# A change to a kernel

A Trainium2 kernel in raw Bass. Each change is traced through the code before it is run; then its result is given, and at the end why.

## The inputs

From the reference program:

~~~python
D_MODEL = 2048
BATCH = 1
SEQ = 256
DEPTH = 1
MIX_WIDTH = D_MODEL
GDN_WIDTH = MIX_WIDTH // 2
GDN_HEAD_DIM = 128
GDN_HEADS = GDN_WIDTH // GDN_HEAD_DIM
GDN_CHUNK = 64
CONV_WIDTH = 4
RG_WIDTH = MIX_WIDTH - GDN_WIDTH
RG_BLOCKS = 8
RG_BLOCK_DIM = RG_WIDTH // RG_BLOCKS
LRU_C = 8.0
N_GROUPS = 4
EXPERTS_PER_GROUP = 8
N_EXPERTS = N_GROUPS * EXPERTS_PER_GROUP
TOP_K = 2
EXPERT_FF = D_MODEL // 4
NORM_EPS = 1e-6
IN_COLS = 4 * GDN_WIDTH + 2 * GDN_HEADS + 2 * RG_WIDTH
kernel_name = "hymba_gdn_rglru_hmoe_block"
~~~

The reference program's inputs, by name, type and shape:

~~~text
x: float32 [1, 256, 2048]
norm_mix_w: float32 [1, 2048]
w_in: float32 [1, 2048, 6160]
gdn_conv_w: float32 [1, 4, 3072]
gdn_a_log: float32 [1, 8]
gdn_dt_bias: float32 [1, 8]
gdn_norm_w: float32 [1, 128]
rg_conv_w: float32 [1, 4, 1024]
rg_conv_b: float32 [1, 1024]
rg_w_rgate: float32 [1, 8, 128, 128]
rg_b_rgate: float32 [1, 1024]
rg_w_igate: float32 [1, 8, 128, 128]
rg_b_igate: float32 [1, 1024]
rg_lambda: float32 [1, 1024]
rg_norm_w: float32 [1, 1024]
w_out: float32 [1, 2048, 2048]
norm_ffn_w: float32 [1, 2048]
router_w_group: float32 [1, 2048, 4]
router_b_group: float32 [1, 4]
router_w_expert: float32 [1, 2048, 32]
router_b_expert: float32 [1, 32]
expert_w1: float32 [1, 32, 2048, 512]
expert_w3: float32 [1, 32, 2048, 512]
expert_w2: float32 [1, 32, 512, 2048]
norm_final_w: float32 [2048]
~~~

## The kernel

This version passes the check below. Parts that the changes do not touch are left out, as marked.

~~~python
from contextlib import ExitStack
import numpy as np
import concourse.bass as bass
from concourse import mybir
# ... lines 5 to 10 stand in the diff
AX = mybir.AxisListType
P = 128
D = 2048
T = 256
NT = T // P
KD = D // P
NH = 8
HD = 128
CH = 64
# ... lines 20 to 22 left out
NG = 4
EG = 8
NE = NG * EG
FF = 512
FC = FF // P
SLOTS = 64
# ... lines 29 to 34 stand in the diff
QSCALE = float(HD) ** -0.5
GELU_C = 0.044715
# ... lines 37 to 42 stand in the diff
C_LV = C_MS + P
C_TRI = C_LV + LEVELS * P
C_ONE = C_TRI + P
C_IO = C_ONE + P
C_GRP = C_IO + SLOTS
C_SEL = C_GRP + NE
C_END = C_SEL + 16
# ... lines 50 to 79 left out
        self.eng, self.sem, self.base, self.n = eng, sem, 0, 0
# ... lines 81 to 95 left out
def build(nc, ins, out, slots=SLOTS):
    (x, norm_mix_w, w_in, gdn_conv_w, gdn_a_log, gdn_dt_bias, gdn_norm_w, rg_conv_w, rg_conv_b, rg_w_rgate,
     rg_b_rgate, rg_w_igate, rg_b_igate, rg_lambda, rg_norm_w, w_out, norm_ffn_w, router_w_group,
     router_b_group, router_w_expert, router_b_expert, expert_w1, expert_w3, expert_w2, norm_final_w, const) = ins
    with ExitStack() as ctx:
        def sb(name, shape, dt=F32):
            return ctx.enter_context(nc.sbuf_tensor(name, shape, dt))
# ... lines 103 to 111 stand in the diff
        mixT = sb("mixT", [P, KD, T])
        cst = sb("cst", [P, C_END])
        ye = sb("ye", [P, 2, 1024])
        misc = sb("misc", [P, 2688])
        class Region:
            def __init__(self, ap, size):
                self.ap, self.size, self.at = ap, size, 0
            def take(self, *dims):
                n = int(np.prod(dims))
                a = self.ap[:, self.at:self.at + n]
                self.at += n
                assert self.at <= self.size, (self.at, self.size)
                if len(dims) == 1:
                    return a
                names = "abcd"[:len(dims)]
                return a.rearrange(f"p ({' '.join(names)}) -> p {' '.join(names)}", **dict(zip(names, dims)))
# ... lines 128 to 172 left out
        stat = sb("stat", [P, 8])
        rows = sb("rows", [16, 2, T])
        rsel = sb("rsel", [16, 2, T])
        xn = mixT[:, :, :].rearrange("p (t k) i -> p t (k i)", t=NT)
        R0 = Region(fw[:, RING * PIECE:], 6144)
        junk = R0.take(D)
        wba = R0.take(KD, 16)
        vec = R0.take(2, P)
        bar = R0.take(12, T)
        tkn = R0.take(4, NT, 16)
        lamt = R0.take(6, NH)
# ... lines 184 to 192 stand in the diff
        yg = R4.take(T)
        junk1 = R4.take(P)
        og = R4.take(T)
        R4.at = 0
        lg = R4.take(NT, 8)
        le = R4.take(NT, NE)
        lm = R4.take(NT, NE)
        oh = R4.take(2, NT, NE)
# ... lines 201 to 203 left out
        gts = R4.take(NT, 8)
        slot = R4.take(NT, NE + 2)
        gate = R4.take(NT, NE)
# ... lines 207 to 225 stand in the diff
        s_cst = sem("s_cst")
        s_x = sem("s_x")
        s_vec = sem("s_vec")
        s_wba = sem("s_wba")
        s_win = [sem(f"s_win{b}") for b in range(RING)]
# ... lines 231 to 239 left out
        s_wfin = sem("s_wfin")
# ... lines 241 to 303 left out
        s_mix = sem("s_mix")
        l_dve = sem("l_dve")
        l_act = sem("l_act")
# ... lines 307 to 321 stand in the diff
        s_gex = sem("s_gex")
        s_route = sem("s_route")
        s_oh = sem("s_oh")
        s_rank = sem("s_rank")
        s_nr = sem("s_nr")
        s_ew = [sem(f"s_ew{b}") for b in range(6)]
# ... lines 328 to 334 stand in the diff
        s_add = [sem("s_add0"), sem("s_add1")]
        s_xeA = sem("s_xeA")
        s_xeD = sem("s_xeD")
        s_H = sem("s_H")
        s_hs = sem("s_hs")
        s_HT = sem("s_HT")
        s_eth = sem("s_eth")
        s_g = sem("s_g")
        s_Y = sem("s_Y")
        s_yeA = sem("s_yeA")
        s_yeD = sem("s_yeD")
# ... lines 346 to 355 left out
        CAP = slots
        @block.sync
        def _(sp):
            sp.dma_start(xn, x_v).then_inc(s_x, 16)
            sp.dma_start(cst[:, :], const).then_inc(s_cst, 16)
# ... lines 361 to 370 left out
            for to, of in rv:
                sp.dma_start(to, of).then_inc(s_vec, 16)
            sp.dma_start(wba, w_in_v[:, :, 4 * GW:4 * GW + 2 * NH]).then_inc(s_wba, 16)
            sp.wait_ge(s_init, 1)
            sp.dma_start(par16[8:16, 0:1], gdn_a_log.rearrange("a h -> h a")).then_inc(s_alog, 16)
            sp.dma_start(par16[8:16, 1:2], gdn_dt_bias.rearrange("a h -> h a")).then_inc(s_alog, 16)
            def slot_free(g):
                sp.wait_ge(s_restD, g - RING + 1)
                sp.wait_ge(s_restP, g - RING + 1)
            def load_block(h, b):
                sp.dma_start(raw[:, b % RING].rearrange("p (k n) -> p k n", k=KD),
                             w_in_v[:, :, bass.ds(h * P + BLOCK_COL[b], P)]).then_inc(s_win[b % RING], 16)
            def load_rg(h):
                sp.dma_start(rgw[:, 0, :], rg_w_rgate[0, h]).then_inc(s_rgw, 16)
                sp.dma_start(rgw[:, 1, :], rg_w_igate[0, h]).then_inc(s_rgw, 16)
# ... lines 386 to 390 left out
            with sp.Fori(1, NH) as h:
# ... lines 392 to 394 left out
                sp.wait_ge(s_rgmm, h)
                load_rg(h)
            for m, (n, c) in enumerate(WOUT):
                slot_free(NH * 6 + m)
                sp.dma_start(raw[:, m % RING].rearrange("p (k n) -> p k n", k=4),
                             w_out_v[:, c * 4:c * 4 + 4, n * 512:(n + 1) * 512]).then_inc(s_win[m % RING], 16)
                if m == RING - 1:
                    sp.wait_ge(s_prm, 1)
                    sp.dma_start(x2, x_v).then_inc(s_x2r, 16)
                    sp.dma_start(rw[:, :, 0:NG], router_w_group[0].rearrange("(k p) n -> p k n", p=P)).then_inc(s_rw, 16)
# ... lines 405 to 413 stand in the diff
                    src = (expert_w1, expert_w3)[which][0, e].rearrange("(p c k) n -> p c (k n)", p=P, c=2)[:, half]
                else:
                    src = expert_w2[0, e].rearrange("(p c k) n -> p c (k n)", p=P, c=2)[:, which]
                sp.dma_start(ewp[piece], src).then_inc(s_ew[piece], 16)
            sp.wait_ge(s_mixL, 3)
            sp.wait_ge(s_mixLP, 2)
            load_expert(0, 0)
            load_expert(0, 1)
# ... lines 422 to 428 stand in the diff
                with sp.Fori(1, NE) as e:
                    for piece in range(6):
                        sp.wait_ge(s_ed, (r * NE + e - 1) * 6 + piece + 1)
                        load_expert(e, piece)
                with sp.If(r + 1 < rounds):
                    for piece in range(6):
# ... lines 435 to 440 stand in the diff
            sp.wait_ge(s_out, 16 * NT)
        @block.tensor
        def _(pe):
            def mm(o, l, r, start, stop):
                return nc.tensor.matmul(o, l, r, start=start, stop=stop, skip_group_check=True)
            def tr(o, i, n=P):
                return nc.tensor.transpose(o, i, ident[0:n, 0:n])
# ... lines 448 to 450 left out
            tr(bank[7][:, 96:201], vec[0:105, 1, :], 105).then_inc(s_vecT, 1)
# ... lines 452 to 484 left out
            def begin(h):
# ... lines 486 to 495 left out
                mm(bank[5][:, T:], rgw[:, 1, :], xc, True, True).then_inc(s_rgmm, 1)
# ... lines 497 to 499 left out
            def heads(h, fill, lead):
# ... lines 501 to 538 left out
                for c in range(NC):
                    t, lo = c // 2, c % 2 * CH
# ... lines 541 to 558 left out
            def square_sums(h):
                pe.wait_ge(s_sq, h * 2 + 2)
                mm(bank[4][:, :], ones, sq.rearrange("p a b -> p (a b)"), True, True).then_inc(s_nss, 1)
# ... lines 562 to 638 left out
            for m in range(10, 16):
# ... lines 640 to 642 left out
                if n and not second:
                    transposes(n - 1)
                if n and second:
# ... lines 646 to 691 stand in the diff
                            for which in range(2):
                                l = mm(bank[2][which * 64:which * 64 + 64, :],
                                       xT[:, half * 8 + k, j * SLOTS:(j + 1) * SLOTS],
                                       ewp[half * 2 + which].rearrange("p (k n) -> p k n", n=FF)[:, k, :],
                                       half == 0 and k == 0, half == 1 and k == KD // 2 - 1)
                                if k == KD // 2 - 1:
                                    l.then_inc(s_ed, 1)
                    pe.wait_ge(s_hs, e + 1)
                    for k in range(FC):
# ... lines 701 to 733 stand in the diff
            act.wait_ge(s_x, 16)
            act.wait_ge(s_init, 1)
            for t in range(NT):
                link(act.activation(junk, xn[:, t], ACT.Square, accum_out=stat[:, t:t + 1]))
            act.activation(stat[:, 2:4], stat[:, 0:2], ACT.Sqrt, scale=1.0 / D, bias=eps_c[:, 0:1]).then_inc(s_xss, 1)
            act.wait_ge(s_par, 1)
            for k2 in range(1, KD // 2, 2):
                act.wait_ge(s_xT, k2 + 1)
                for k in range(2):
                    l = act.activation(hT[:, 2 * k2 + k, :], bank[k2 % 4][:, k * T:(k + 1) * T], ACT.Copy,
                                       scale=mixw[:, 2 * k2 + k:2 * k2 + k + 1])
                l.then_inc(s_hTa, 1)
            for c in range(4):
                act.wait_ge(s_hT, c + 1)
                act.wait_ge(s_hTa, c + 1)
                act.activation(parts[:, 0, c * 4:c * 4 + 4, :], hT[:, c * 4:c * 4 + 4, :], ACT.Copy).then_inc(s_hH, 1)
            def high(g, slot, use, halves=(0, 1)):
                act.wait_ge(s_win[slot], use * 16)
                if not (isinstance(g, int) and g < RING):
                    act.wait_ge(s_proj, g - RING + 1)
                for i in halves:
                    cols = slice(i * PIECE // 2, (i + 1) * PIECE // 2)
                    act.activation(wparts[:, slot, 0, cols], raw[:, slot, cols], ACT.Copy).then_inc(s_high, 1)
# ... lines 757 to 761 left out
            act.activation(lamt[:, 1], lamt[:, 0], ACT.Exp, scale=-1.0).then_inc(s_lex, 1)
            act.wait_ge(s_ba, 1)
            act.activation(bar[0:16, 0], bank[4][0:16, 0:T], ACT.Tanh, scale=0.5).then_inc(s_bath, 1)
            act.wait_ge(s_barow, 1)
            act.activation(bar[0:16, 3], bar[0:16, 2], ACT.Exp, scale=-1.0).then_inc(s_bath, 1)
            def evac(h, b, halves=(0, 1)):
# ... lines 768 to 771 left out
                act.activation((th[:, 0], th[:, 1], th[:, 2], zr, xr, gg)[b], src, ACT.Copy).then_inc(s_evac, 1)
                if halves:
                    high(h * 6 + b + RING, b % RING, h * 2 + b // RING + 2, halves)
            def tanh_half(h, b):
                act.wait_ge(s_conv, h * 3 + b + 1)
                act.activation(th[:, b], cq[:, b], ACT.Tanh, scale=0.5).then_inc(s_th, 1)
            def roots(h):
                act.wait_ge(s_nss, h + 1)
                act.activation(rr, bank[4][:, :].rearrange("p (a b) -> p a b", a=2), ACT.Sqrt,
                               scale=1.0 / HD, bias=eps_c[:, 0:1]).then_inc(s_rt, 1)
            def begin(h):
# ... lines 783 to 788 left out
                act.activation(gl2, gg, ACT.Square, scale=GELU_C ** 0.5).then_inc(s_gsq, 1)
                act.wait_ge(s_rgmm, h + 1)
                act.wait_ge(s_sel, h + 1)
                act.activation(lru[:, 0], bank[5][:, 0:T], ACT.Tanh, scale=0.5, bias=ph_bias(0)).then_inc(s_ri, 1)
                act.activation(lru[:, 1], bank[5][:, T:], ACT.Tanh, scale=0.5, bias=ph_bias(1)).then_inc(s_ri, 1)
# ... lines 794 to 800 left out
                act.activation(lru[:, 5], lru[:, 2], ACT.Tanh).then_inc(s_a, 1)
                act.wait_ge(s_gv, h + 1)
                act.activation(gl2, gl2, ACT.Tanh, scale=GELU_S).then_inc(s_gth, 1)
# ... lines 804 to 807 left out
                act.activation(lru[:, 4], lru[:, 5], ACT.Sqrt, scale=-1.0).then_inc(s_mu, 1)
            def heads(h, evac_next, tanh_next, late_next, mix=None):
# ... lines 810 to 816 left out
                for lv in range(1, LEVELS):
                    act.wait_ge(s_P, h * LEVELS + lv + 1)
                    act.activation(pm, bank[3][:, T:].rearrange("p (t i) -> p t i", t=NT), ACT.Copy).then_inc(s_Pc, 1)
# ... lines 820 to 828 left out
                act.activation(nwT, bank[6][:, 0:T], ACT.Copy, scale=-1.0).then_inc(s_nw, 1)
                for c in range(NC):
                    lo = c % 2 * CH
                    act.wait_ge(s_v, h * NC + c + 1)
                    act.activation(vn[lo:lo + CH, c // 2, :], bank[5][lo:lo + CH, 0:P], ACT.Copy).then_inc(s_vn, 1)
# ... lines 834 to 841 left out
                act.activation(sq[:, 1], lru[:, 1], ACT.Square, scale=0.5).then_inc(s_sq, 1)
# ... lines 843 to 868 left out
            def mix_high():
                act.wait_ge(s_proj, NH * 6)
                act.wait_ge(s_mix, 8)
                for lo, hi in ((0, 4), (8, 12)):
                    act.activation(parts[:, 0, lo:hi, :], mixT[:, lo:hi, :], ACT.Copy).then_inc(s_mixH, 1)
            def mix_high_late(n):
                if n == 3:
                    act.wait_ge(s_mix, 2 * NH - 2)
                    for lo, hi in ((4, 7), (12, 15)):
                        act.activation(parts[:, 0, lo:hi, :], mixT[:, lo:hi, :], ACT.Copy).then_inc(s_mixH, 1)
            at = {("e", 0): 3, ("e", 1): 4, ("t", 1): 5, ("e", 2): 6, ("e", 3): 7}
# ... lines 880 to 884 left out
            act.wait_ge(s_mix, 2 * NH)
# ... lines 886 to 890 left out
            for n in range(4):
# ... lines 892 to 899 left out
                for i in range(2):
                    l = act.activation(hT[:, 4 * n + 2 * i:4 * n + 2 * i + 2, :],
                                       bank[2 * n + i][:, :].rearrange("p (k i) -> p k i", k=2), ACT.Copy)
                l.then_inc(s_h2T, 1)
            act.wait_ge(s_sumd, 1)
            act.activation(stat[:, 2:4], stat[:, 0:2], ACT.Sqrt, scale=1.0 / D, bias=eps_c[:, 0:1]).then_inc(s_hss, 1)
# ... lines 906 to 913 stand in the diff
                               accum_out=gts[:, t, 1:2])
                l = act.activation(gts[:, t, 3:4], gts[:, t, 2:3], ACT.Exp)
# ... lines 916 to 944 stand in the diff
                act.activation(stat[:, 2 + t:3 + t], stat[:, t:t + 1], ACT.Sqrt, scale=1.0 / D,
                               bias=eps_c[:, 0:1]).then_inc(s_frt, 1)
        @block.vector
        def _(dve):
            link = Link(dve, l_dve)
            V = nc.vector
            def log1p(out_, u, tmp, x2_, r_):
                link(V.tensor_scalar(tmp, u, 2.0, None, ALU.add))
# ... lines 953 to 977 left out
            for t in range(NT):
                V.tensor_scalar(xn[:, t], xn[:, t], stat[:, 4 + t:5 + t], None, ALU.mult).then_inc(s_xh, 1)
# ... lines 980 to 985 left out
            for c in range(4):
                dve.wait_ge(s_hH, c + 1)
                V.tensor_tensor(parts[:, 1, c * 4:c * 4 + 4, :], hT[:, c * 4:c * 4 + 4, :],
                                parts[:, 0, c * 4:c * 4 + 4, :], ALU.subtract).then_inc(s_hL, 1)
            def rest(g, slot):
                dve.wait_ge(s_high, g * 2 + 2)
                V.tensor_tensor(wparts[:, slot, 1, 0:SPLIT], raw[:, slot, 0:SPLIT], wparts[:, slot, 0, 0:SPLIT],
                                ALU.subtract).then_inc(s_restD, 1)
# ... lines 994 to 1012 left out
            V.tensor_tensor(B[7].rearrange("p (c i) -> p c i", c=NC), b8[:, :, CH - 1:CH].broadcast_to([16, NC, CH]),
                            b8, ALU.subtract).then_inc(s_barow, 1)
# ... lines 1015 to 1035 left out
            def silu(h, b):
                dve.wait_ge(s_th, h * 3 + b + 1)
                V.scalar_tensor_tensor(cq[:, b], th[:, b], 1.0, cq[:, b], ALU.add, ALU.mult).then_inc(s_silu, 1)
# ... lines 1039 to 1048 left out
            def begin(h):
                dve.wait_ge(s_gsq, h + 1)
                V.scalar_tensor_tensor(gl2, gl2, 1.0, gg, ALU.add, ALU.mult).then_inc(s_gv, 1)
# ... lines 1052 to 1059 left out
                V.tensor_scalar(lru[:, 2], lru[:, 0], 1.0, ph[:, Q_LAM:Q_LAM + 1], ALU.add, ALU.mult).then_inc(s_la, 1)
# ... lines 1061 to 1071 left out
                V.scalar_tensor_tensor(lru[:, 5], lru[:, 4], 1.0, lru[:, 5], ALU.add, ALU.mult).then_inc(s_m2, 1)
# ... lines 1073 to 1075 left out
            def finish(h):
                V.tensor_tensor(mixT[:, h, :], og, rr[:, 0], ALU.mult).then_inc(s_mix, 1)
# ... lines 1078 to 1240 left out
            V.tensor_reduce(stat[:, 0:2], sums[:, :, :], AX.X, ALU.add).then_inc(s_sumd, 1)
            dve.wait_ge(s_hss, 1)
            V.reciprocal(stat[:, 4:6], stat[:, 2:4]).then_inc(s_rstd, 1)
# ... lines 1244 to 1251 left out
            for t in range(NT):
# ... lines 1253 to 1260 left out
                link(V.tensor_tensor(gts[:, t, 2:3], m8[:, t, 1:2], m8[:, t, 0:1], ALU.subtract))
# ... lines 1262 to 1265 left out
                    dve.wait_ge(s_gex, 1)
                link(V.tensor_copy(i8[:, t], i8u[:, t]))
                for k in range(2):
# ... lines 1269 to 1275 stand in the diff
            link(V.reciprocal(gcol[:, :, 0:1], gts[:, :, 5:6]))
            link(V.tensor_tensor(gcol[:, :, 1:2], gcol[:, :, 0:1], gts[:, :, 3:4], ALU.mult))
            for t in range(NT):
                link(V.tensor_scalar(gate[:, t], oh[:, 0, t], gcol[:, t, 0:1], None, ALU.mult))
# ... lines 1280 to 1288 stand in the diff
            for q in range(2, T // CAP):
# ... lines 1290 to 1351 stand in the diff
                dve.wait_ge(s_frt, t + 1)
                link(V.reciprocal(stat[:, 4 + t:5 + t], stat[:, 2 + t:3 + t]))
                V.scalar_tensor_tensor(x2[:, t], x2[:, t], stat[:, 4 + t:5 + t], wfin, ALU.mult, ALU.mult)\
                    .then_inc(s_fin, 1)
        @block.gpsimd
        def _(pool):
            G = nc.gpsimd
            def decays(h):
                pool.wait_ge(s_exp, h * 2 + 2)
                mq = cst[:, C_MQ:C_MQ + P].rearrange("p (a i) -> p a i", a=1).broadcast_to([P, NT, P])
                G.tensor_tensor(dec[:, :, 0, :], gexp, mq, ALU.mult).then_inc(s_dec, 1)
                G.tensor_tensor(dec[:, :, 1, :], gexp, bm, ALU.mult).then_inc(s_dec, 1)
            def heads(h):
                pool.wait_ge(s_nat, h + 1)
                for o, q in ((rhs[:, 1], Q_KB), (kdec, Q_KDEC)):
                    G.tensor_tensor(o, nat[:, 1], ph[:, q:q + NT].rearrange("p (q a) -> p q a", a=1)
                                    .broadcast_to([P, NT, P]), ALU.mult).then_inc(s_kb, 1)
                pool.wait_ge(s_aa, h + 1)
                for lv in range(LEVELS):
                    m = cst[:, C_LV + lv * P:C_LV + (lv + 1) * P].rearrange("p (a i) -> p a i", a=1)
                    G.tensor_tensor(atm[:, lv], aa[:, :, 1, :], m.broadcast_to([P, NT, P]), ALU.mult).then_inc(s_atm, 1)
            def rest(g, slot):
                pool.wait_ge(s_high, g * 2 + 2)
# ... lines 1375 to 1380 stand in the diff
            with pool.Fori(1, NH) as i:
                heads(i - 1)
                for b in range(6):
                    rest(i * 6 + b + 2, (b + 2) % RING)
                decays(i)
            heads(NH - 1)
            for m in range(2, 8):
                rest(NH * 6 + m, m % RING)
            for n, lo, hi in ((3, 4, 7), (4, 12, 15)):
                pool.wait_ge(s_mixH, n)
                G.tensor_tensor(parts[:, 1, lo:hi, :], mixT[:, lo:hi, :], parts[:, 0, lo:hi, :], ALU.subtract)\
# ... lines 1392 to 1402 stand in the diff
        "expert_w2", "norm_final_w"]
def kernel(**inputs):
    import numpy as _np
# ... lines 1406 to 1420 left out
~~~

## The check

Each version is built for the chip and then run in the instruction-level simulator with its race detector on. The run must end, and the outputs must be finite and agree with the reference within bounds. A version can fail by a data race, a semaphore race, a deadlock, NaN or inf, wrong values, a read of memory that it has not written, or a refusal by the build. The simulator fills memory that was never written with NaN and refuses most reads of bytes that still belong to an earlier tile.

## Change 1, to the kernel above

~~~diff
--- before.py
+++ after.py
@@ -5,6 +5,7 @@
 F32 = mybir.dt.float32
 F32R = mybir.dt.float32r
 I32 = mybir.dt.int32
+BF16 = mybir.dt.bfloat16
 U32 = mybir.dt.uint32
 ALU = mybir.AluOpType
 ACT = mybir.ActivationFunctionType
@@ -29,6 +30,7 @@
 PIECE = 2048
 RING = 3
 SPLIT = 1280
+COMB = (6, 7, 0, 1)
 WOUT = [(n, c) for n in range(4) for c in (0, 2)] + [(n, c) for n in range(4) for c in (1, 3)]
 LEVELS = 6
 EPS = 1e-6
@@ -37,6 +39,8 @@
 GELU_S = 0.7978845608028654
 HD2 = D // 2
 NP = NE // 2
+QUAD = 4
+NQUAD = NE // QUAD
 C_ID = 0
 C_MQ = C_ID + P
 C_MS = C_MQ + P
@@ -103,9 +107,18 @@
         def sem(name):
             return ctx.enter_context(nc.semaphore(name))
         bank = [ctx.enter_context(nc.psum_tensor(f"bank{i}", [P, 512], F32)) for i in range(8)]
-        with nc.sbuf_tensor("act_parts", [P, 2, KD, T], F32R) as ap_, nc.sbuf_tensor("w_parts", [P, RING, 2, PIECE],
-                                                                                    F32R) as wp_:
-            parts, wparts = ap_, wp_
+        with ExitStack() as rounded:
+            def sbr(name, shape):
+                return rounded.enter_context(nc.sbuf_tensor(name, shape, F32R))
+            parts = sbr("act_parts", [P, 2, KD, T])
+            wparts = sbr("w_parts", [P, RING, 2, PIECE])
+            sbr("ew5_r", [P, 4096])
+            fw_r = sbr("fw_r", [P, 6 * 2048])
+            sbr("hT_r", [P, KD * T])
+            sbr("mixT_r", [P, KD * T])
+            cst_r = sbr("cst_r", [P, C_END])
+            ye_r = sbr("ye_r", [P, 2, 1024])
+            misc_r = sbr("misc_r", [P, 2688])
         ew = sb("ew", [P, 6, 4096])
         fw = sb("fw", [P, 6 * 2048])
         hT = sb("hT", [P, KD, T])
@@ -184,9 +197,9 @@
         par16 = R0.take(4)
         cmask = R0.take(T)
         x2 = fw[:, 8192:12288].rearrange("p (t d) -> p t d", t=NT)
-        hn = fw[:, 0:4096].rearrange("p (t d) -> p t d", t=NT)
-        wfin = fw[:, 4096:6144]
-        wffn = ye[:, :, :].rearrange("p a b -> p (a b)")
+        hn_hi = [fw_r[:, t * D:(t + 1) * D] for t in range(NT)]
+        hn_lo = [fw_r[:, 4096:6144], misc_r[:, 0:D]]
+        wfin = fw[:, 0:D]
         rw = fw[:, 6144:6144 + KD * 36].rearrange("p (k n) -> p k n", k=KD)
         rb = fw[:, 6720:6756]
         R4 = Region(fw[:, 6756:8192], 1436)
@@ -207,19 +220,26 @@
         gcol = R4.take(NT, 2)
         i8u = sb("i8u", [P, NT, 8], U32)
         nrounds = sb("nrounds", [P, 1], I32)
+        ffnp = sb("ffnp", [P, KD])
+        gs = sb("gs", [P, QUAD])
+        tri_one = sb("tri_one", [P, 2 * P], BF16)
+        ohs = sb("ohs", [P, NT, NE], BF16)[:, :, :]
+        gq = sb("gq", [P, NT, QUAD])[:, :, :]
         R5 = Region(ew[:, 0, :], 4096)
         ewp = [ew[:, 5, :], mixT[:, :, :].rearrange("p a b -> p (a b)"), ew[:, 3, :], ew[:, 4, :], ew[:, 2, :],
                ew[:, 1, :]]
-        y_pair = ye[:, :, :]
+        y_hi = ye_r[:, :, :]
         hs = R5.take(FF)
         eth = R5.take(FC, SLOTS)
         gT = R5.take(FC, SLOTS)
-        pick = R5.take(NT, 2, SLOTS)
-        place = R5.take(NT, 2, 2, SLOTS)
-        placeT = R5.take(2, T)
-        R6 = Region(hT[:, :, :].rearrange("p a b -> p (a b)"), 4096)
-        xT = R6.take(KD, P)
-        junk2 = R6.take(D)
+        pick = R5.take(NT, 2, 3 * SLOTS)
+        R5r = Region(parts[:, 0].rearrange("p a b -> p (a b)"), 4096)
+        R5r.at = R5.at - NT * 2 * 3 * SLOTS
+        pickr = R5r.take(NT, 2, 3 * SLOTS)
+        placeT = R5r.take(2, 2, T)
+        y_lo = [R5r.take(1024), cst_r[:, C_MQ:C_MQ + 1024]]
+        xT = hT[:, :, :]
+        junk2 = fw[:, D:2 * D]
         junk3 = fw[:, 7600:8112]
         ident = cst[:, C_ID:C_ID + P]
         ones = cst[:, C_ONE:C_ONE + P]
@@ -307,15 +327,19 @@
         l_pool = sem("l_pool")
         s_x2r = sem("s_x2r")
         s_x2 = sem("s_x2")
-        s_wffn = sem("s_wffn")
+        s_ffnp = sem("s_ffnp")
         s_rw = sem("s_rw")
         s_hss = sem("s_hss")
         s_sums = sem("s_sums")
         s_rstd = sem("s_rstd")
-        s_hscaled = sem("s_hscaled")
         s_sumd = sem("s_sumd")
         s_rws = sem("s_rws")
-        s_hn = sem("s_hn")
+        s_hnH = sem("s_hnH")
+        s_hnL = sem("s_hnL")
+        s_gsm = sem("s_gsm")
+        s_gs = sem("s_gs")
+        s_gs0 = sem("s_gs0")
+        s_tri = sem("s_tri")
         s_h2T = sem("s_h2T")
         s_h2mm = sem("s_h2mm")
         s_lgt = sem("s_lgt")
@@ -328,7 +352,6 @@
         s_ed = sem("s_ed")
         s_pick = sem("s_pick")
         s_xg = sem("s_xg")
-        s_place = sem("s_place")
         s_placeT_mm = sem("s_placeT_mm")
         s_placeT = sem("s_placeT")
         s_comb = sem("s_comb")
@@ -405,9 +428,7 @@
                     sp.dma_start(rw[:, :, NG:], router_w_expert[0].rearrange("(k p) n -> p k n", p=P)).then_inc(s_rw, 16)
                     sp.dma_start(rb[:, 0:NG], router_b_group.broadcast_to([P, NG])).then_inc(s_rw, 16)
                     sp.dma_start(rb[:, NG:], router_b_expert.broadcast_to([P, NE])).then_inc(s_rw, 16)
-                if m == 10:
-                    sp.wait_ge(s_mix, 2 * NH)
-                    sp.dma_start(wffn, norm_ffn_w.broadcast_to([P, D])).then_inc(s_wffn, 16)
+                    sp.dma_start(ffnp[:, :], norm_ffn_w[0].rearrange("(p k) -> p k", k=KD)).then_inc(s_ffnp, 16)
             def load_expert(e, piece):
                 half, which = piece // 2, piece % 2
                 if piece < 4:
@@ -422,7 +443,6 @@
             for piece in range(2, 6):
                 sp.wait_ge(s_proj, NH * 6 + min(12 + piece, 16))
                 load_expert(0, piece)
-            sp.dma_start(wfin, norm_final_w.rearrange("(a d) -> a d", a=1).broadcast_to([P, D])).then_inc(s_wfin, 16)
             sp.wait_ge(s_nr, 1)
             rounds = sp.value_load(nrounds[0:1, 0:1], min_val=1, max_val=T // CAP)
             with sp.Fori(0, rounds) as r:
@@ -435,6 +455,8 @@
                         sp.wait_ge(s_ed, (r * NE + NE - 1) * 6 + piece + 1)
                         load_expert(0, piece)
                 sp.nop()
+            sp.wait_ge(s_xg, rounds * (8 * NQUAD))
+            sp.dma_start(wfin, norm_final_w.rearrange("(a d) -> a d", a=1).broadcast_to([P, D])).then_inc(s_wfin, 16)
             for t in range(NT):
                 sp.wait_ge(s_fin, t + 1)
                 sp.dma_start(out_v[:, t], x2[:, t]).then_inc(s_out, 16)
@@ -646,46 +668,87 @@
                     logits(n - 1)
             transposes(3)
             logits(3).then_inc(s_lgt, 1)
+            pe.wait_ge(s_tri, 1)
             pe.wait_ge(s_oh, 1)
-            for t in range(NT):
-                for u in range(t + 1):
-                    for q in range(2):
-                        mm(bank[5][:, t * NE:(t + 1) * NE], cst[:, C_TRI:C_TRI + P] if u == t else ones,
-                           oh[:, q, u, :], u == 0 and q == 0, u == t and q == 1)
-            for u in range(NT):
-                for q in range(2):
-                    l = mm(bank[5][:, 2 * NE:3 * NE], ones, oh[:, q, u, :], u == 0 and q == 0, u == 1 and q == 1)
-            l.then_inc(s_rank, 1)
-            pe.wait_ge(s_hn, NT)
+            hot = ohs.rearrange("p t e -> p (t e)")
+            tri, one = tri_one[:, 0:P], tri_one[:, P:2 * P]
+            mm(bank[5][:, 0:2 * NE], tri, hot, True, False)
+            mm(bank[5][:, NE:2 * NE], one, hot[:, 0:NE], False, True)
+            mm(bank[5][:, 2 * NE:3 * NE], one, hot[:, 0:NE], True, False)
+            mm(bank[5][:, 2 * NE:3 * NE], one, hot[:, NE:], False, True).then_inc(s_rank, 1)
+            pe.wait_ge(s_hnH, NT)
             pe.wait_ge(s_nr, 1)
             rounds = pe.value_load(nrounds[0:1, 0:1], min_val=1, max_val=T // CAP)
-            def gather(n, r, p):
-                pe.wait_ge(s_pick, r * (NP + 1) + p + 1)
-                for q in range(4):
-                    if q >= 2:
-                        pe.wait_ge(s_xeA if q % 2 else s_xeD, n * 2 + 1)
-                    for c in range(4):
-                        for t in range(NT):
-                            l = mm(bank[q % 2][:, c * P:(c + 1) * P], hn[:, t, (q * 4 + c) * P:(q * 4 + c + 1) * P],
-                                   pick[:, t].rearrange("p a b -> p (a b)"), t == 0, t == NT - 1)
+            def gather_mm(o, k, t, lo, first, last):
+                return mm(o, (hn_lo if lo else hn_hi)[t][:, k * P:(k + 1) * P], pickr[:, t, :, 0:P], first, last)
+            def gate_slots():
+                for j in range(QUAD):
+                    for t in range(NT):
+                        c = j // 2 * 3 * SLOTS + j % 2 * SLOTS
+                        l = mm(bank[7][64:64 + SLOTS, j:j + 1],
+                               pick[:, t].rearrange("p a s -> p (a s)")[:, c:c + SLOTS],
+                               gq[:, t, j:j + 1], t == 0, t == NT - 1)
+                l.then_inc(s_gsm, 1)
+            def gather_first(n):
+                pe.wait_ge(s_pick, n + 1)
+                for lo in range(2):
+                    if lo:
+                        pe.wait_ge(s_hnL, NT)
+                    for g in range(8):
+                        if g == 7 and lo == 0:
+                            gate_slots()
+                            pe.wait_ge(s_gs, n + 1)
+                        for c in range(2):
+                            for t in range(NT):
+                                l = gather_mm(bank[g][:, c * T:(c + 1) * T], 2 * g + c, t, lo, lo == 0 and t == 0,
+                                              lo == 1 and t == NT - 1)
+                        if lo:
+                            l.then_inc(s_xg, 1)
+            def gather_next(n):
+                pe.wait_ge(s_pick, n + 1)
+                for t in range(NT):
+                    pe.wait_ge(s_add[t], n * 8 - 4)
+                gate_slots()
+                for g in range(8):
+                    if g >= 2:
+                        pe.wait_ge(s_xeA if g % 2 else s_xeD, n * 4 + g // 2)
+                    for c in range(2):
+                        for lo in range(2):
+                            for t in range(NT):
+                                l = gather_mm(bank[g % 2][:, c * T:(c + 1) * T], 2 * g + c, t, lo, lo == 0 and t == 0,
+                                              lo == 1 and t == NT - 1)
                     l.then_inc(s_xg, 1)
-            def combine(m):
-                pe.wait_ge(s_placeT, m + 1)
-                pe.wait_ge(s_yeA, m * 2 + 2)
+            def combine(n, pair):
+                m = pe.snap(n * 2 + pair)
+                pe.wait_ge(s_placeT, n + 1)
+                pe.wait_ge(s_yeA, m * 8 + 8)
                 pe.wait_ge(s_yeD, m * 2 + 2)
                 for i in range(8):
                     t, col = i // 4, i % 4
-                    if i >= 2:
-                        pe.wait_ge(s_add[(i - 2) // 4], m * 4 + (i - 2) % 4 + 1)
-                    mm(bank[6 + i % 2][:, :], placeT[:, col // 2, t * P:(t + 1) * P],
-                       y_pair[:, col // 2, col % 2 * 512:col % 2 * 512 + 512], True, True).then_inc(s_comb, 1)
-            def pair(n, r, p, first):
-                gather(n, r, p)
-                pe.wait_ge(s_xeA, n * 2 + 2)
-                pe.wait_ge(s_xeD, n * 2 + 2)
-                for j in range(2):
-                    e = pe.snap(n * 2 + j)
+                    if i >= 4:
+                        pe.wait_ge(s_add[0], m * 4 + i - 3)
+                    o = bank[COMB[i % 4]][:, :]
+                    w = placeT[:, pair, col // 2, t * P:(t + 1) * P]
+                    c = slice(col % 2 * 512, col % 2 * 512 + 512)
+                    mm(o, w, y_hi[:, col // 2, c], True, False)
+                    mm(o, w, y_lo[col // 2][:, c], False, True).then_inc(s_comb, 1)
+            def places(n, first):
+                if not first:
+                    for t in range(NT):
+                        pe.wait_ge(s_add[t], n * 8)
+                for pair in range(2):
+                    for v in range(2):
+                        for t in range(NT):
+                            l = tr(bank[6 + pair][:, (v * NT + t) * P:(v * NT + t + 1) * P],
+                                   pick[:, t, pair, v * SLOTS:v * SLOTS + P])
+                l.then_inc(s_placeT_mm, 1)
+            def quad(n, q, first, last):
+                for j in range(QUAD):
+                    e = pe.snap(n * QUAD + j)
                     for half in range(2):
+                        if j == 0:
+                            pe.wait_ge(s_xeA, n * 4 + 2 + 2 * half)
+                            pe.wait_ge(s_xeD, n * 4 + 2 + 2 * half)
                         for which in range(2):
                             pe.wait_ge(s_ew[half * 2 + which], e * 16 + 16)
                         for k in range(KD // 2):
@@ -701,33 +764,37 @@
                         l = tr(bank[3][:, k * P:(k + 1) * P], hs.rearrange("p (f k) -> p k f", k=FC)[:, k])
                     l.then_inc(s_HT, 1)
                     if j == 0 and not first:
-                        combine(pe.snap(n - 1))
+                        combine(pe.snap(n - 1), 1)
                     if j == 1:
-                        pe.wait_ge(s_place, n + 1)
-                        for v in range(2):
-                            for t in range(NT):
-                                l = tr(bank[6][:, (v * NT + t) * P:(v * NT + t + 1) * P],
-                                       place[:, t, v].rearrange("p a b -> p (a b)"))
-                        l.then_inc(s_placeT_mm, 1)
-                        pe.wait_ge(s_yeA, n * 2 + 1)
-                        pe.wait_ge(s_yeD, n * 2 + 1)
+                        places(n, first)
+                    if j == 2:
+                        combine(n, 0)
+                    if j == 3 and not last:
+                        gather_next(pe.snap(n + 1))
                     pe.wait_ge(s_g, e + 1)
+                    if j == 0:
+                        if not first:
+                            pe.wait_ge(s_yeD, e)
+                    else:
+                        pe.wait_ge(s_yeD, e)
                     for k in range(FC):
                         if k % 2 == 0:
                             pe.wait_ge(s_ew[4 + k // 2], e * 16 + 16)
                         w2 = ewp[4 + k // 2].rearrange("p (k n) -> p k n", n=D)
                         for i in range(2):
                             for side in range(2):
-                                col = (side ^ j) * HD2 + i * 512
+                                col = (side ^ (j % 2)) * HD2 + i * 512
                                 l = mm(bank[4 + i][side * 64:side * 64 + 64, :], gT[:, k, :],
                                        w2[:, k % 2, col:col + 512], k == 0, k == FC - 1)
                         if k % 2:
                             l.then_inc(s_ed, 1)
             with pe.Fori(0, rounds) as r:
-                pair(pe.snap(r * NP), r, 0, True)
-                with pe.Fori(1, NP) as p:
-                    pair(pe.snap(r * NP + p), r, p, False)
-                combine(pe.snap(r * NP + (NP - 1)))
+                gather_first(pe.snap(r * NQUAD))
+                quad(pe.snap(r * NQUAD), 0, True, False)
+                with pe.Fori(1, NQUAD - 1) as q:
+                    quad(pe.snap(r * NQUAD + q), q, False, False)
+                quad(pe.snap(r * NQUAD + (NQUAD - 1)), NQUAD - 1, False, True)
+                combine(pe.snap(r * NQUAD + (NQUAD - 1)), 1)
         @block.scalar
         def _(act):
             link = Link(act, l_act)
@@ -906,8 +973,8 @@
             act.wait_ge(s_rstd, 1)
             act.wait_ge(s_proj, NH * 6 + 16)
             for t in range(NT):
-                act.activation(hn[:, t].rearrange("q (k p) -> q k p", k=KD), x2[:, t].rearrange("q (p k) -> q k p", k=KD),
-                               ACT.Copy, scale=stat[:, 4 + t:5 + t]).then_inc(s_hscaled, 1)
+                act.activation(hn_hi[t].rearrange("q (k p) -> q k p", k=KD), x2[:, t].rearrange("q (p k) -> q k p", k=KD),
+                               ACT.Copy, scale=stat[:, 4 + t:5 + t]).then_inc(s_hnH, 1)
             act.wait_ge(s_gex, 1)
             for t in range(NT):
                 act.activation(le[:, t, 0:NG], lg[:, t, 0:NG], ACT.Exp, bias=gts[:, t, 0:1],
@@ -916,29 +983,49 @@
             l.then_inc(s_route, 1)
             act.wait_ge(s_nr, 1)
             rounds = act.value_load(nrounds[0:1, 0:1], min_val=1, max_val=T // CAP)
+            act.wait_ge(s_ffnp, 16)
+            act.wait_ge(s_gs0, 1)
+            def gate_slots(n):
+                act.wait_ge(s_gsm, n + 1)
+                act.activation(gs[64:64 + SLOTS, :], bank[7][64:64 + SLOTS, 0:QUAD], ACT.Copy).then_inc(s_gs, 1)
+            def gathered(n, banks):
+                for g in (1, 3, 5, 7):
+                    act.wait_ge(s_xg, n * 8 + g + 1)
+                    for c in range(2):
+                        l = act.activation(xT[:, 2 * g + c, :], bank[banks[g]][:, c * T:(c + 1) * T], ACT.Copy,
+                                           scale=ffnp[:, 2 * g + c:2 * g + c + 1])
+                    l.then_inc(s_xeA, 1)
+            def quad(n, last):
+                for j in range(QUAD):
+                    e = act.snap(n * QUAD + j)
+                    act.wait_ge(s_ed, e * 6 + 4)
+                    if j == 0:
+                        act.wait_ge(s_gs, n + 1)
+                    act.activation(hs, bank[2][:, :], ACT.Copy, scale=gs[:, j:j + 1]).then_inc(s_hs, 1)
+                    act.wait_ge(s_HT, e + 1)
+                    act.activation(eth, bank[3][:, :].rearrange("p (k i) -> p k i", k=FC)[:, :, 0:SLOTS],
+                                   ACT.Tanh, scale=0.5).then_inc(s_eth, 1)
+                    if j == 1:
+                        act.wait_ge(s_placeT_mm, n + 1)
+                        for pair in range(2):
+                            l = act.activation(placeT[:, pair].rearrange("p v t -> p (v t)"), bank[6 + pair][:, :],
+                                               ACT.Copy)
+                        l.then_inc(s_placeT, 1)
+                    if j == 3 and not last:
+                        nn = act.snap(n + 1)
+                        gate_slots(nn)
+                        gathered(nn, (0, 1) * 4)
+                    act.wait_ge(s_ed, e * 6 + 6)
+                    for side in range(2):
+                        for i in range(2):
+                            act.activation(y_hi[side * 64:side * 64 + 64, side ^ (j % 2), i * 512:(i + 1) * 512],
+                                           bank[4 + i][side * 64:side * 64 + 64, :], ACT.Copy).then_inc(s_yeA, 1)
             with act.Fori(0, rounds) as r:
-                with act.Fori(0, NP) as p:
-                    n = act.snap(r * NP + p)
-                    for q in (1, 3):
-                        act.wait_ge(s_xg, n * 4 + q + 1)
-                        act.activation(xT[:, q * 4:q * 4 + 4, :], bank[1][:, :].rearrange("p (k i) -> p k i", k=4),
-                                       ACT.Copy).then_inc(s_xeA, 1)
-                    for j in range(2):
-                        e = act.snap(n * 2 + j)
-                        act.wait_ge(s_ed, e * 6 + 4)
-                        act.activation(hs, bank[2][:, :], ACT.Copy).then_inc(s_hs, 1)
-                        act.wait_ge(s_HT, e + 1)
-                        act.activation(eth, bank[3][:, :].rearrange("p (k i) -> p k i", k=FC)[:, :, 0:SLOTS],
-                                       ACT.Tanh, scale=0.5).then_inc(s_eth, 1)
-                        if j == 1:
-                            act.wait_ge(s_placeT_mm, n + 1)
-                            act.activation(placeT.rearrange("p v t -> p (v t)"), bank[6][:, :], ACT.Copy)\
-                                .then_inc(s_placeT, 1)
-                        act.wait_ge(s_ed, e * 6 + 6)
-                        for side in range(2):
-                            l = act.activation(y_pair[side * 64:side * 64 + 64, side ^ j, 512:],
-                                               bank[5][side * 64:side * 64 + 64, :], ACT.Copy)
-                        l.then_inc(s_yeA, 1)
+                gate_slots(act.snap(r * NQUAD))
+                gathered(act.snap(r * NQUAD), range(8))
+                with act.Fori(0, NQUAD - 1) as q:
+                    quad(act.snap(r * NQUAD + q), False)
+                quad(act.snap(r * NQUAD + (NQUAD - 1)), True)
             for t in range(NT):
                 act.wait_ge(s_add[t], rounds * (4 * NP))
                 link(act.activation(junk2, x2[:, t], ACT.Square, accum_out=stat[:, t:t + 1]))
@@ -1269,7 +1356,8 @@
                     l = V.tensor_scalar(oh[:, k, t], cst[:, C_IO:C_IO + NE], i8[:, t, k:k + 1], None, ALU.is_equal)
                 if t == 0:
                     link(l)
-            l.then_inc(s_oh, 1)
+            link(l)
+            V.tensor_tensor(ohs, oh[:, 0], oh[:, 1], ALU.add).then_inc(s_oh, 1)
             dve.wait_ge(s_route, 1)
             link(V.tensor_scalar(gts[:, :, 4:5], gts[:, :, 3:4], 1.0, None, ALU.add))
             link(V.tensor_tensor(gts[:, :, 5:6], gts[:, :, 4:5], gts[:, :, 1:2], ALU.mult))
@@ -1280,9 +1368,8 @@
                 link(V.scalar_tensor_tensor(gate[:, t], oh[:, 1, t], gcol[:, t, 1:2], gate[:, t], ALU.mult, ALU.add))
             dve.wait_ge(s_rank, 1)
             link(V.memset(slot[:, :, NE:], -1.0))
-            link(V.tensor_tensor(le, oh[:, 0], oh[:, 1], ALU.add))
             link(V.scalar_tensor_tensor(slot[:, :, 0:NE], bank[5][:, 0:NT * NE].rearrange("p (t e) -> p t e", t=NT), 1.0,
-                                        le, ALU.add, ALU.mult))
+                                        ohs, ALU.add, ALU.mult))
             link(V.tensor_scalar(slot[:, :, 0:NE], slot[:, :, 0:NE], -1.0, None, ALU.add))
             link(V.tensor_reduce(cnt[:, 0:1], bank[5][:, 2 * NE:3 * NE], AX.X, ALU.max))
             link(V.tensor_scalar(cnt[:, 1:2], cnt[:, 0:1], float(CAP), 1.0, ALU.is_gt, ALU.add))
@@ -1290,62 +1377,81 @@
                 link(V.scalar_tensor_tensor(cnt[:, 1:2], cnt[:, 0:1], float(q * CAP), cnt[:, 1:2],
                                             ALU.is_gt, ALU.add))
             V.tensor_copy(nrounds[:, :], cnt[:, 1:2]).then_inc(s_nr, 1)
+            iota = cst[:, C_IO:C_IO + CAP].rearrange("p (a s) -> p a s", a=1)
+            def picks(q):
+                V.tensor_copy(gq, gate[:, :, bass.ds(q * QUAD, QUAD)])
+                for t in range(NT):
+                    for j in range(QUAD):
+                        blocks = pickr[:, t, j // 2].rearrange("p (b s) -> p b s", b=3)
+                        s = slot[:, t, bass.ds(q * QUAD + j, 1)]
+                        if j % 2 == 0:
+                            l = V.tensor_scalar(blocks[:, 0:3:2, 0:CAP], iota.broadcast_to([P, 2, CAP]), s, None,
+                                                ALU.is_equal)
+                        else:
+                            l = V.tensor_scalar(blocks[:, 1:2, 0:CAP], iota, s, None, ALU.is_equal)
+                l.then_inc(s_pick, 1)
+            V.memset(gs[:, :], 1.0).then_inc(s_gs0, 1)
+            if CAP < SLOTS:
+                link(V.memset(pick, 0.0))
+            picks(0)
+            for t in range(NT):
+                dve.wait_ge(s_hnH, t + 1)
+                V.scalar_tensor_tensor(hn_lo[t].rearrange("q (k p) -> q k p", k=KD),
+                                       x2[:, t].rearrange("q (p k) -> q k p", k=KD), stat[:, 4 + t:5 + t],
+                                       hn_hi[t].rearrange("q (k p) -> q k p", k=KD), ALU.mult, ALU.subtract)\
+                    .then_inc(s_hnL, 1)
             dve.wait_ge(s_nr, 1)
             rounds = dve.value_load(nrounds[0:1, 0:1], min_val=1, max_val=T // CAP)
-            iota = cst[:, C_IO:C_IO + CAP]
-            def picks(p):
-                for t in range(NT):
-                    for j in range(2):
-                        l = V.tensor_scalar(pick[:, t, j, 0:CAP], iota, slot[:, t, bass.ds(p * 2 + j, 1)], None,
-                                            ALU.is_equal)
-                l.then_inc(s_pick, 1)
-            def adds(m):
+            def gathered(n, banks):
+                for g in (0, 2, 4, 6):
+                    dve.wait_ge(s_xg, n * 8 + g + 1)
+                    for c in range(2):
+                        l = V.tensor_scalar(xT[:, 2 * g + c, :], bank[banks[g]][:, c * T:(c + 1) * T],
+                                            ffnp[:, 2 * g + c:2 * g + c + 1], None, ALU.mult)
+                    l.then_inc(s_xeD, 1)
+            def adds(n, pair):
+                m = dve.snap(n * 2 + pair)
                 for i in range(8):
                     t, col = i // 4, i % 4
                     x2c = x2[:, t, col * 512:(col + 1) * 512]
                     dve.wait_ge(s_comb, m * 8 + i + 1)
-                    V.tensor_tensor(x2c, x2c, bank[6 + i % 2][:, :], ALU.add).then_inc(s_add[t], 1)
-            def pair(n, p, first):
-                for q in (0, 2):
-                    dve.wait_ge(s_xg, n * 4 + q + 1)
-                    V.tensor_copy(xT[:, q * 4:q * 4 + 4, :], bank[0][:, :].rearrange("p (k i) -> p k i", k=4))\
-                        .then_inc(s_xeD, 1)
+                    V.tensor_tensor(x2c, x2c, bank[COMB[i % 4]][:, :], ALU.add).then_inc(s_add[t], 1)
+            def quad(n, q, first, last):
                 b3 = bank[3][:, :].rearrange("p (k i) -> p k i", k=FC)
-                for j in range(2):
-                    e = dve.snap(n * 2 + j)
+                for j in range(QUAD):
+                    e = dve.snap(n * QUAD + j)
                     dve.wait_ge(s_eth, e + 1)
                     V.scalar_tensor_tensor(eth, eth, 1.0, b3[:, :, 0:SLOTS], ALU.add, ALU.mult).then_inc(s_u, 1)
                     dve.wait_ge(s_u, e + 1)
                     V.scalar_tensor_tensor(gT, eth, 0.5, b3[:, :, SLOTS:], ALU.mult, ALU.mult).then_inc(s_g, 1)
-                    if j == 0:
-                        picks(p + 1)
-                        if not first:
-                            adds(dve.snap(n - 1))
-                            for t in range(NT):
-                                dve.wait_ge(s_add[t], n * 4)
-                        for v in range(2):
-                            for t in range(NT):
-                                for i in range(2):
-                                    c = bass.ds(p * 2 + (i ^ v), 1)
-                                    l = V.tensor_scalar(place[:, t, v, i, 0:CAP], iota, slot[:, t, c], gate[:, t, c],
-                                                        ALU.is_equal, ALU.mult)
-                        l.then_inc(s_place, 1)
-                    dve.wait_ge(s_ed, e * 6 + 6)
+                    if j == 0 and not first:
+                        adds(dve.snap(n - 1), 1)
+                    if j == 1 and not last:
+                        dve.wait_ge(s_placeT_mm, n + 1)
+                        picks(q + 1)
+                    if j == 2:
+                        adds(n, 0)
+                    if j == 3 and not last:
+                        gathered(dve.snap(n + 1), (0, 1) * 4)
                     for side in range(2):
-                        l = V.tensor_copy(y_pair[side * 64:side * 64 + 64, side ^ j, 0:512],
-                                          bank[4][side * 64:side * 64 + 64, :])
+                        for i in range(2):
+                            half = side ^ (j % 2)
+                            rows, cols = slice(side * 64, side * 64 + 64), slice(i * 512, (i + 1) * 512)
+                            dve.wait_ge(s_yeA, e * 4 + side * 2 + i + 1)
+                            l = V.tensor_tensor(y_lo[half][rows, cols], bank[4 + i][rows, :], y_hi[rows, half, cols],
+                                                ALU.subtract)
                     l.then_inc(s_yeD, 1)
-            if CAP < SLOTS:
-                link(V.memset(pick, 0.0))
-                link(V.memset(place, 0.0))
+            dve.wait_ge(s_ffnp, 16)
             with dve.Fori(0, rounds) as r:
                 link.enter(r, 1)
+                gathered(dve.snap(r * NQUAD), range(8))
+                quad(dve.snap(r * NQUAD), 0, True, False)
+                with dve.Fori(1, NQUAD - 1) as q:
+                    quad(dve.snap(r * NQUAD + q), q, False, False)
+                quad(dve.snap(r * NQUAD + (NQUAD - 1)), NQUAD - 1, False, True)
+                adds(dve.snap(r * NQUAD + (NQUAD - 1)), 1)
+                link(V.tensor_scalar(slot, slot, -float(CAP), None, ALU.add))
                 picks(0)
-                pair(dve.snap(r * NP), 0, True)
-                with dve.Fori(1, NP) as p:
-                    pair(dve.snap(r * NP + p), p, False)
-                adds(dve.snap(r * NP + (NP - 1)))
-                link(V.tensor_scalar(slot, slot, -float(CAP), None, ALU.add))
                 link.leave(rounds)
             dve.wait_ge(s_wfin, 16)
             for t in range(NT):
@@ -1375,6 +1481,7 @@
                 G.tensor_tensor(wparts[:, slot, 1, SPLIT:], raw[:, slot, SPLIT:], wparts[:, slot, 0, SPLIT:],
                                 ALU.subtract).then_inc(s_restP, 1)
             pool.wait_ge(s_cst, 16)
+            G.tensor_copy(tri_one[:, :], cst[:, C_TRI:C_TRI + 2 * P]).then_inc(s_tri, 1)
             for g in range(8):
                 rest(g, g % RING)
             decays(0)
@@ -1392,11 +1499,6 @@
                     .then_inc(s_mixLP, 1)
             for m in range(8, 16):
                 rest(NH * 6 + m, m % RING)
-            pool.wait_ge(s_wffn, 16)
-            for t in range(NT):
-                pool.wait_ge(s_hscaled, t + 1)
-                h3 = hn[:, t].rearrange("q (k p) -> q k p", k=KD)
-                G.tensor_tensor(h3, h3, wffn.rearrange("q (p k) -> q k p", k=KD), ALU.mult).then_inc(s_hn, 1)
 _INS = ["x", "norm_mix_w", "w_in", "gdn_conv_w", "gdn_a_log", "gdn_dt_bias", "gdn_norm_w", "rg_conv_w", "rg_conv_b",
         "rg_w_rgate", "rg_b_rgate", "rg_w_igate", "rg_b_igate", "rg_lambda", "rg_norm_w", "w_out", "norm_ffn_w",
         "router_w_group", "router_b_group", "router_w_expert", "router_b_expert", "expert_w1", "expert_w3",
~~~

### Trace

1. The diff, hunk by hunk.
- Constants: `BF16`, `COMB = (6, 7, 0, 1)`, `QUAD = 4`, `NQUAD = 8`.
- Allocation: nine F32R tensors open and close in `rounded`, before `ew`, `fw`, `hT`, `mixT`, `cst`, `ye`, `misc`.
- Views: `hn_hi`/`hn_lo` replace `hn` and `y_hi` replaces `y_pair`; `wfin`, `junk2`, `xT`, `placeT` move or grow; `y_lo`, `pickr`, `ffnp`, `gs`, `tri_one`, `ohs`, `gq` are new.
- Semaphores: `s_ffnp`, `s_hnH`, `s_hnL`, `s_gsm`, `s_gs`, `s_gs0`, `s_tri` arrive; `s_wffn`, `s_hscaled`, `s_hn`, `s_place` go.
- SP: `ffnp` load; `wfin` load after the rounds.
- PE: bf16 ranks, `gather_first`, `gather_next`, `gate_slots`, `places`, `combine` by pair, `quad`.
- ACT: `hn_hi`, `gs`, odd-`g` evacuation, `y_hi`.
- DVE: `ohs`, `picks` by quad, `hn_lo`, even-`g` evacuation, `y_lo`, `adds`.
- Pool: the `tri_one` copy is added and the `hn` weight multiply is removed.

2. Do the F32R overlays match? `act_parts` is 2*16*256 = 8192 words and `w_parts` 3*2*2048 = 12288. With `ew5_r` at 4096 they make 24576 = 6*4096, the size of `ew`. `fw_r`, `hT_r`, `mixT_r`, `cst_r`, `ye_r`, `misc_r` then have the sizes of their plain partners in the printed order. In R5, `hs` 512 + `eth` 256 + `gT` 256 puts `pick` at 1024, and it takes 768. `R5r.at` = 1792-768 = 1024, so `pickr` names the same bytes. `placeT` is 1792..2816 and `y_lo[0]` 2816..3840, inside 4096. `y_lo[1]` is `cst` 128..1152, and C_TRI = 384+6*128 = 1152, so it ends exactly where the triangle starts. The masks beneath serve only the head stage, which is over.

3. Ranks. `G.tensor_copy(tri_one...)` follows `s_cst`; PE waits `s_tri` and `s_oh`. Values 0, 1 and 2 are exact in bf16. On bank 5 the first matmul starts over columns 0..63, the second adds to 32..63, then columns 64..95 start and accumulate at once. Could the third matmul's start hurt the first two? It clears bits, not data, and nothing accumulates into 0..63 afterwards. Sound.

4. `picks`: for even j it writes blocks 0 and 2, for odd j block 1. The slice `0:P` is [even, odd], and `SLOTS:SLOTS+P` is [odd, even]. `y_hi` half 0 holds rows 0..63 from even j and 64..127 from odd j; half 1 is the reverse. With `v*SLOTS` in `places` and `placeT[:, pair, col // 2]`, rows and halves agree.

5. `gather_next`, middle quad n=1 (first call at j==3 of n=0). It waits `s_pick` 2 and `s_add[t]` 4, which is `adds(0, 0)`. Per bank the nest is c, then lo, then t: hi t0 starts, hi t1, lo t0 and lo t1 accumulate, and only then does c=1 start. Each group is closed before the next start in its bank. From g=2 on, `n*4 + g // 2` is 5 at g=2 for `s_xeD`: the even-`g` evacuations of n=0 count 4 and g=0 of n=1 makes 5. This closes.

6. `gather_first`, n=0. Its nest is lo outermost, then g, then c, then t, with start `lo == 0 and t == 0`. Bank 0 by hand:
- lo=0, c=0, t=0: start, columns 0..255 written.
- lo=0, c=0, t=1: adds; bits set on 0..255.
- lo=0, c=1, t=0: start again, into columns 256..511 of the same bank.
- lo=0, c=1, t=1: adds on 256..511.
- lo=1, c=0, t=0: no start, columns 0..255.
- lo=1, c=0, t=1: no start, columns 0..255.
- lo=1, c=1: no start, columns 256..511.
Does the second start reach columns 0..255? The Trainium skill's PSUM page says a starting matmul clears the written-bits of the whole 2 KiB bank on the quadrants it writes, whichever bytes it covers, and that two groups open at once there cannot both use it. Each bank is [P, 512] fp32, exactly 2 KiB, and both groups write all 128 partitions. So at lo=1, c=0, t=0 the bits of 0..255 are clear, and the matmul overwrites the hi sum. At t=1 it adds the second lo part. c=1 keeps its bits and is right.

7. Does anything restore the lost sum? Between bank 0's two passes only the gathers of the other banks, `gate_slots()`, `pe.wait_ge(s_gs, n + 1)` and `pe.wait_ge(s_hnL, NT)` intervene. `gathered(..., range(8))` on ACT and DVE then copies `bank[g][:, c*T:(c+1)*T]` into `xT[:, 2 * g + c, :]` for both c. Thus every even block k = 0, 2, ..., 14 of `xT` holds only the gathered `hn_lo`, the remainder after F32R rounding of `hn_hi`. The data are finite but nearly zero: half of the contraction for experts 0..3 is lost in every round. No error or hang arises from this.

8. `gate_slots` in bank 7, `[64:128, j]`: each j is start then add, closed before the next j. Bank 7's gather waits `s_gs`, after ACT has read it. `gs[0:64]` comes from the memset under `s_gs0`. All new `gs` reads are covered.

9. Deadlock check, quad n=0. PE j=0: gather, H, transposes; then `s_g` 1. DVE j=0 waits `s_eth`, posts `s_g`, then waits `s_yeA`, which ACT posts after `s_ed` 6. PE j=1 `places` then meets DVE's `s_placeT_mm` wait for `picks(1)`. PE j=2 `combine(0, 0)` needs `s_yeA` 8 and `s_yeD` 2, both from j=0 and j=1; `adds(0, 0)` follows DVE's `s_g` for j=2. PE j=3 gathers with ACT and DVE at `gathered(1)`. For n=1, j=0 PE waits `s_yeD` 4, from the previous quad. No cycle appears.

10. Last quad n=7: `combine(7, 1)` waits `s_yeA` 128 and `s_yeD` 32. Are banks 6, 7, 0, 1 free of `adds(7, 0)`? The last `s_yeD` instruction is behind those adds on DVE, whose queue is strict FIFO. So the `s_yeD` increment that PE waits for covers the adds before it; each of those adds also precedes `dve.wait_ge(s_yeA, ...)` instructions far later in the chain, and the DVE page has a held next op start only when the pipe empties. No ordering doubt remains here.

11. `wfin` over `hn_hi[0]`: SP waits `s_xg` at `rounds * 64`, and each quad posts 8, so all gathers are over. `junk2` over `hn_hi[1]` is behind the final `s_add`. Earlier users of `misc` under `hn_lo[1]`, and how the norm weight reaches the router, are in lines left out.

12. Weighing: the certain fault is in step 6, on every schedule, at the first gather. The run should end with finite outputs; rows routed to experts 0..3 receive expert results from half the features, a gross error rather than a rounding one. The forecast is wrong values.

Verdict before the run: it gives wrong values (chance of passing: 12 in 100).

### Result

The version read memory that it had not written, or went out of bounds.

~~~text
RuntimeError: Attempt to read data for sbuf tensor ew (id: 15) accessed memory that's potentially conflicting with
  - act_parts (line 112, 
~~~

## Trying a fix

The message, cut after `act_parts (line 112`, refuses a read through `ew` (id 15) of bytes belonging to `act_parts`. Step 2 found that `pickr` names the same bytes as `pick`, words 1024 to 1791 of `ew[:, 0]`, but not the consequence. `picks` writes only `pickr`, through `parts`; `gate_slots` and the transposes in `places` then read `pick`, through `ew`. The line `R5r.at = R5.at - NT * 2 * 3 * SLOTS` makes the overlay. A repair needs an F32 copy written under its own name. Two copies do not fit R5: 1024 + 768 + 768 + 1024 + 1024 = 4608 exceeds 4096. R4 likely has 768 free words. The `CAP < SLOTS` memset has the same slip and must clear both. Step 6's second start is a separate fault, also mended: only c == 0 may start.

~~~diff
--- before.py
+++ after.py
@@ -233,7 +233,7 @@
         eth = R5.take(FC, SLOTS)
         gT = R5.take(FC, SLOTS)
-        pick = R5.take(NT, 2, 3 * SLOTS)
+        pick = R4.take(NT, 2, 3 * SLOTS)
         R5r = Region(parts[:, 0].rearrange("p a b -> p (a b)"), 4096)
-        R5r.at = R5.at - NT * 2 * 3 * SLOTS
+        R5r.at = R5.at
         pickr = R5r.take(NT, 2, 3 * SLOTS)
         placeT = R5r.take(2, 2, T)
@@ -701,5 +701,6 @@
                         for c in range(2):
                             for t in range(NT):
-                                l = gather_mm(bank[g][:, c * T:(c + 1) * T], 2 * g + c, t, lo, lo == 0 and t == 0,
+                                l = gather_mm(bank[g][:, c * T:(c + 1) * T], 2 * g + c, t, lo,
+                                              lo == 0 and c == 0 and t == 0,
                                               lo == 1 and t == NT - 1)
                         if lo:
@@ -1383,15 +1384,17 @@
                 for t in range(NT):
                     for j in range(QUAD):
-                        blocks = pickr[:, t, j // 2].rearrange("p (b s) -> p b s", b=3)
                         s = slot[:, t, bass.ds(q * QUAD + j, 1)]
-                        if j % 2 == 0:
-                            l = V.tensor_scalar(blocks[:, 0:3:2, 0:CAP], iota.broadcast_to([P, 2, CAP]), s, None,
-                                                ALU.is_equal)
-                        else:
-                            l = V.tensor_scalar(blocks[:, 1:2, 0:CAP], iota, s, None, ALU.is_equal)
+                        for dst in (pick, pickr):
+                            blocks = dst[:, t, j // 2].rearrange("p (b s) -> p b s", b=3)
+                            if j % 2 == 0:
+                                l = V.tensor_scalar(blocks[:, 0:3:2, 0:CAP], iota.broadcast_to([P, 2, CAP]), s, None,
+                                                    ALU.is_equal)
+                            else:
+                                l = V.tensor_scalar(blocks[:, 1:2, 0:CAP], iota, s, None, ALU.is_equal)
                 l.then_inc(s_pick, 1)
             V.memset(gs[:, :], 1.0).then_inc(s_gs0, 1)
             if CAP < SLOTS:
                 link(V.memset(pick, 0.0))
+                link(V.tensor_copy(pickr, pick))
             picks(0)
             for t in range(NT):
~~~

Each copy of the selection is now written and read under one tensor, and `s_pick` follows both writes. `placeT` and `y_lo[0]` keep their offsets. The first start clears each gather bank's bits; c == 1 then overwrites and the remainder passes add. Risks: takes in lines left out may leave R4 short of 768 words, the new `pick` overlaps `junk3`, whose uses are likely finished, and semaphore or race faults may have been hidden behind the refused read. Chance of passing: 69 in 100.

The patched version passed the check.

The check passes, so the capacity guess about R4's left-out takes held; the patched version was not run on a chip. No run tested the single start or the `CAP < SLOTS` copy alone. That `junk3` is no longer used when `pick` is written rests on lines left out. For the refused read the patch only quiets the check, by giving each name its own bytes, at the price of 768 words in R4 and eight more selections per `picks` call; the single start is what a chip would need. "A repair needs an F32 copy" is too strong: reading the bytes through their writer's tensor would also meet the rule.

## Why change 1 failed

Deciding rule: for most reads, the simulator wants the bytes read through the tensor that wrote them last. It comes from the check and the message. Before the change, `pick` was written and read under `ew`.

The instruction is likely the matmul in `gate_slots`, which `gather_first` issues at `g == 7 and lo == 0`; `places` comes later.

On a chip this read would likely get the right bits: same addresses, values 0 and 1, ordered by `pe.wait_ge(s_pick, n + 1)`. Only the checker objects (not run on a chip).

The extra start in `gather_first` is another matter: it would harm a chip under the PSUM page's zero-region rule.

The trace in hindsight. Step 2 computed that "`pickr` names the same bytes" and went on to the next view, treating equal addresses as enough. Whether each read used the writer's name was never asked. Step 4 followed the writes through `blocks = pickr[...]` and the layout of `places`, and step 8 covered `gate_slots` but closed only on `gs`. The check's stated refusal of bytes belonging to an earlier tile would have shown the fault.

Step 6's bank clear is sound by the PSUM page. But the overwriting matmul stands at `lo == 1`, after `gate_slots` at `lo == 0`, so ranking it first in step 12 was wrong. Step 12's "The run should end with finite outputs" was false: the refused read stopped it.

Step 10 also leaned on the VectorE pipe emptying and left out that page's warning that the DRAIN is no data-visibility fence. The patched version keeps those lines and passes.

To carry over. When a change overlays tensors on the same SBUF bytes, list for each view the tensor that last writes its bytes and the tensor named by each read; equal addresses do not satisfy this checker.
